# A change to a kernel

A Trainium2 kernel in raw Bass. Each change is traced through the code before it is run; then its result is given, and at the end why.

## The inputs

From the reference program:

~~~python
D_MODEL = 1024
BATCH = 1
SEQ = 1024
DEPTH = 1
DEC_BATCH = 8
DEC_SEQ = 8
PAST_LEN = 256
PAGE_SIZE = 128
ATT_WIDTH = D_MODEL // 2
SSM_WIDTH = D_MODEL - ATT_WIDTH
HEAD_DIM = 64
V_DIM = 2 * HEAD_DIM
N_HEADS = ATT_WIDTH // V_DIM
SSM_GROUP = 16
N_SSM_GROUPS = SSM_WIDTH // SSM_GROUP
SSM_STATE = 64
N_EXPERTS = 16
N_EXPERT_GROUPS = 4
EXPERTS_PER_GROUP = N_EXPERTS // N_EXPERT_GROUPS
TOP_K = 2
D_EXPERT = 512
Q_BLOCK = 128
DN_ALPHA = (2 * DEPTH) ** 0.25
DN_BETA = (8 * DEPTH) ** -0.25
LN_EPS = 1e-5
RMS_EPS = 1e-5
kernel_name = "hymba_s5_diffattn_moe_deepnorm_step"
~~~

The reference program's inputs, by name, type and shape:

~~~text
x_prompt: float32 [1, 1024, 1024]
x_sample: float32 [8, 8, 1024]
cache_k: float32 [1, 20, 128, 4, 128]
cache_v: float32 [1, 20, 128, 4, 128]
state_ssm_re: float32 [1, 8, 32, 64]
state_ssm_im: float32 [1, 8, 32, 64]
page_table: int32 [8, 2]
w_in: float32 [1, 1024, 2048]
w_out: float32 [1, 1024, 1024]
ln1_g: float32 [1, 1024]
ln1_b: float32 [1, 1024]
ln2_g: float32 [1, 1024]
ln2_b: float32 [1, 1024]
lambda_q1: float32 [1, 64]
lambda_k1: float32 [1, 64]
lambda_q2: float32 [1, 64]
lambda_k2: float32 [1, 64]
subln_g: float32 [1, 128]
ssm_lambda_re: float32 [1, 32, 64]
ssm_lambda_im: float32 [1, 32, 64]
ssm_log_dt: float32 [1, 32]
ssm_b_re: float32 [1, 32, 64, 16]
ssm_b_im: float32 [1, 32, 64, 16]
ssm_c_re: float32 [1, 32, 16, 64]
ssm_c_im: float32 [1, 32, 16, 64]
ssm_d: float32 [1, 512]
ssm_w_glu: float32 [1, 512, 512]
ssm_b_glu: float32 [1, 512]
router_w: float32 [1024, 16]
router_bias: float32 [16]
moe_w_gate: float32 [1, 16, 1024, 512]
moe_w_up: float32 [1, 16, 1024, 512]
moe_w_down: float32 [1, 16, 512, 1024]
~~~

## The kernel

This version passes the check below. Parts that the changes do not touch are left out, as marked.

~~~python
from contextlib import ExitStack
import numpy as np
import concourse.bass as bass
from concourse import mybir
F32 = mybir.dt.float32
I32 = mybir.dt.int32
F32R = mybir.dt.float32r
ALU = mybir.AluOpType
ACT = mybir.ActivationFunctionType
AX = mybir.AxisListType
P = 128
D = 1024
KD = D // P
SEQ = 1024
NB_DEC, T_DEC = 8, 8
NS = NB_DEC * T_DEC
N = SEQ + NS
QB = SEQ // P
NBLK = QB + 1
H = 4
DH = 64
W = 512
PAGE = 128
NPG = 2
PAST = NPG * PAGE
# ... lines 26 to 30 left out
PR = G // 2
E, EG = 16, 4
FE = 512
KF = FE // P
NEG = -1.0e30
EPS = 1e-5
ALPHA = 2.0 ** 0.25
LAM_INIT = 0.8 - 0.6
SLOTB = 128
NSB = (2 * N) // SLOTB + E + 3
USED_PAIRS = (2 * N) // SLOTB // 2
WCOLS = KD * FE * 2 + KF * D
# ... lines 43 to 47 left out
def rows(b):
    return P if b < QB else NS
# ... lines 50 to 53 left out
    def sem(name):
        taken.append(nc.alloc_semaphore(name))
        return taken[-1]
# ... lines 57 to 59 left out
        self.eng, self.sem, self.n = eng, sem, 0
# ... lines 61 to 64 left out
def attend(nc, io, s):
    steps = [(h, i) for h in range(H) for i in (range(QB) if h % 2 == 0 else range(QB - 1, -1, -1))]
    with ExitStack() as c:
        sb = lambda n, sh, dt=F32: c.enter_context(nc.sbuf_tensor(n, sh, dt))
        sem = semaphores(nc, c)
        bias = sb("bias", [P, H, SEQ])
        S = [[sb(f"S{k}{j}", [P, SEQ]) for j in range(2)] for k in range(2)]
# ... lines 72 to 86 left out
        scored, biased, exped = sem("scored"), sem("biased"), sem("exped")
        mixed, turned, turned_kept, summed, out_kept, squared, r_seq = (sem(n) for n in (
            "mixed", "turned", "turned_kept", "summed", "out_kept", "squared", "r_seq"))
        with nc.Block() as block:
            @block.sync
            def _(sp):
                for h in range(H):
                    sp.dma_start(s.qT[:, h, :], s.qd[:, h, :]).then_inc(q_in[h], 16)
                    sp.dma_start(bias[:, h, :], io["c_bias"][:, h, :]).then_inc(bias_in[h], 16)
# ... lines 96 to 106 left out
            def scores(pe, n):
# ... lines 108 to 111 left out
                for j in range(2):
                    if n >= 1:
                        pe.wait_ge(biased, 2 * (n - 1) + j + 1)
# ... lines 115 to 127 left out
            def values(pe, n):
# ... lines 129 to 137 left out
                last.then_inc(summed, 1)
# ... lines 139 to 164 left out
            def _(dve):
                def add_bias(n):
# ... lines 167 to 170 left out
                    for j in range(2):
# ... lines 172 to 174 left out
                        nc.vector.tensor_tensor_reduce(
                            S[n % 2][j][:, 0:nk], psS[j][:, 0:nk], bias[:, h, (QB - 1 - i) * P:], -1.0, -NEG,
                            ALU.add, ALU.min, nm[:, n, j:j + 1]).then_inc(biased, 1)
                def mix(n):
# ... lines 179 to 181 left out
                    nc.vector.reciprocal(rl[:, n, :], l[:, n, :]).then_inc(r_seq, 1)
# ... lines 183 to 190 left out
                def keep_out(n):
                    h, i = steps[n]
                    dve.wait_ge(summed, n + 1)
# ... lines 194 to 205 left out
            def square(act, n):
                h, i = steps[n]
                act.wait_ge(out_kept, n + 1)
                if n >= 1:
                    act.wait_ge(squared, n)
                nc.scalar.activation(sq[:, :], s.o[:, i, h * P:(h + 1) * P], ACT.Square,
                                     accum_out=s.ss[:, i, h:h + 1]).then_inc(squared, 1)
            @block.scalar
            def _(act):
                def exps(n):
# ... lines 216 to 219 left out
                    for j in range(2):
                        act.wait_ge(biased, 2 * n + j + 1)
                        nc.scalar.activation(Ex[n % 2][j][:, 0:nk], S[n % 2][j][:, 0:nk], ACT.Exp,
                                             scale=-1.0, bias=nm[:, n, j:j + 1], accum_out=l[:, n, j:j + 1]).then_inc(exped, 1)
                def keep_turned(n):
                    h, i = steps[n]
                    act.wait_ge(turned, n + 1)
                    if n >= 2:
                        act.wait_ge(summed, n - 1)
# ... lines 229 to 240 left out
def load_pages(sp, io, s, cache, dst, done):
    for n in range(NB_DEC * NPG):
        page = sp.value_load(s.ptab[0:1, n:n + 1], min_val=0, max_val=NPOOL - 1)
        src = io[cache][0].rearrange("n p h d -> n p (h d)")[bass.ds(page, 1), :, :]
        sp.dma_start(dst[:, n, :], src.rearrange("o p c -> p (o c)")).then_inc(done, 16)
def sample(nc, io, s):
    KC = PAST + NS
    STEP = NPG * NS + T_DEC
    with ExitStack() as c:
        sb = lambda n, sh, dt=F32: c.enter_context(nc.sbuf_tensor(n, sh, dt))
        sem = semaphores(nc, c)
# ... lines 252 to 269 left out
        def keys_of(h, b, n):
            at = halves[h % 2][b // 4] + b % 4 * PAST
            return s.raw[:, at:at + n * PAST]
        sq = keys_of(0, 0, 1)[0:NS, 0:P]
        def own_page(k, b, j):
            at = b * (NPG * NS) + j * NS
            return own[k][:, at:at + NS]
        with nc.Block() as block:
# ... lines 278 to 290 left out
            def _(pe):
# ... lines 292 to 297 left out
                def scores(h, g):
                    pe.wait_ge(m["k_kept"], 4 * h + g + 1)
                    if h >= 2 and g == 0:
                        pe.wait_ge(m["biased"], h - 1)
# ... lines 302 to 315 left out
                def values(h):
# ... lines 317 to 324 left out
                    last.then_inc(m["summed"], 1)
# ... lines 326 to 343 left out
            def _(dve):
                def add_bias(h):
# ... lines 346 to 348 left out
                    nc.vector.tensor_tensor_reduce(Ex[h % 2][:, :], psS[h % 2][:, 0:KC], bs[:, h, :], 1.0, NEG, ALU.add,
                                                   ALU.max, st[:, h, 0:1]).then_inc(m["biased"], 1)
                    dve.wait_ge(m["biased"], h + 1)
                    nc.vector.tensor_scalar(st[:, h, 1:2], st[:, h, 0:1], -1.0, None, ALU.mult).then_inc(m["negated"], 1)
                def scale(h):
                    dve.wait_ge(m["exped"], h + 1)
                    nc.vector.reciprocal(st[:, h, 3:4], st[:, h, 2:3]).then_inc(m["recip"], 1)
                    dve.wait_ge(m["recip"], h + 1)
                    dve.wait_ge(m["sg_ready"], 1)
                    nc.vector.tensor_scalar(Ex[h % 2][:, :], Ex[h % 2][:, :], st[:, h, 3:4], sg[:, 0:1], ALU.mult,
                                            ALU.mult).then_inc(m["scaled"], 1)
                def keep_pairs(h):
# ... lines 361 to 363 left out
                    if h >= 2:
                        dve.wait_ge(m["summed"], h - 1)
# ... lines 366 to 372 left out
                def put_o(h):
                    dve.wait_ge(m["summed"], h + 1)
                    nc.vector.tensor_copy(s.o[0:NS, QB, h * P:(h + 1) * P], psO[h]).then_inc(m["o_out"], 1)
# ... lines 376 to 395 left out
            def _(act):
                def keep_keys(h):
                    for g in range(4):
# ... lines 399 to 401 left out
                        nc.scalar.activation(keys_of(h, 2 * g, 2), psK[g][:, :], ACT.Copy).then_inc(m["k_kept"], 1)
                def exp(h):
                    act.wait_ge(m["negated"], h + 1)
                    nc.scalar.activation(Ex[h % 2][:, :], Ex[h % 2][:, :], ACT.Exp, bias=st[:, h, 1:2],
                                         accum_out=st[:, h, 2:3]).then_inc(m["exped"], 1)
# ... lines 407 to 414 left out
                for h in range(H):
                    act.wait_ge(m["o_out"], h + 1)
                    if h >= 1:
                        act.wait_ge(m["squared"], h)
                    nc.scalar.activation(sq, s.o[0:NS, QB, h * P:(h + 1) * P], ACT.Square,
                                         accum_out=s.ss[0:NS, QB, h:h + 1]).then_inc(m["squared"], 1)
# ... lines 421 to 440 left out
RING = 5
# ... lines 442 to 448 left out
def project_scan(nc, io, s):
# ... lines 450 to 465 left out
        return NS if tiles[i][0] in ("us", "vs") else rows(tiles[i][1]) if tiles[i][0] == "kn" else P
# ... lines 467 to 473 left out
    with ExitStack() as c:
        sb = lambda n, sh, dt=F32: c.enter_context(nc.sbuf_tensor(n, sh, dt))
        sem = semaphores(nc, c)
# ... lines 477 to 479 left out
        raw = sb("w_raw", [P, RING, W])
# ... lines 481 to 497 left out
        th, kk, rr, ra = (shared[:, 256 + 2 * PR * n:256 + 2 * PR * (n + 1)].rearrange("p (z q) -> p z q", z=2)
# ... lines 499 to 514 left out
        bank = [c.enter_context(nc.psum_tensor(f"pa{i}", [P, 512], F32)) for i in range(8)]
# ... lines 516 to 523 left out
        (par_in, e_ready, h_in, us_in, g_sent, out_sent, seq, cseq, dts, angles, exps, absd, sines, zeroed,
         a_ready, b_ready, negated, ca_ready, k_made, k_kept, vt_made, vt_kept, u_made, u_kept, us_made, us_kept, t_made,
         t_kept, v_made, v_kept, hs_ready, y_made, squared, cubed, tanhed, gelued) = (sem("sc_" + n) for n in (
# ... lines 527 to 534 left out
        def load_chunk(eng, n):
            g, k = divmod(n, KD)
            eng.dma_start(raw[:, n % RING, :], wv[:, k, w_at[g]:w_at[g] + W]).then_inc(w_in[n % RING], 16)
        with nc.Block() as block:
            @block.sync
            def _(sp):
                def load_x(b):
# ... lines 542 to 545 left out
                    sp.dma_start(xn[b % 2][0:rows(b), :], src).then_inc(x_in[b % 2], 16)
# ... lines 547 to 562 left out
                def store(i):
# ... lines 564 to 567 left out
                    if kind[0] == "us":
                        for t in range(T_DEC):
                            sp.dma_start(usd[:, :, t, :], gc(stg[t:NS:T_DEC, z % 4, :])).then_inc(sent[z % 4], 16)
# ... lines 571 to 630 left out
            def _(pe):
# ... lines 632 to 642 left out
                def tile(i):
# ... lines 644 to 647 left out
                    if kind[0] == "kn":
                        a, r = kind[1] * P, tile_rows(i)
                        pe.wait_ge(a_kept, tiles.index(("k", H - 1, span_of[kind[1]])) + 1)
# ... lines 651 to 655 left out
                    for k in range(KD):
                        if i == 0 or group_of[i - 1] != g:
                            pe.wait_ge(w_split, KD * g + k + 1)
                        def ops(a, b):
# ... lines 660 to 663 left out
                            at, n, m = spans[kind[2]]
                            some = xf[b][:, k * N:k * N + m * P].rearrange("p (t n) -> p t n", n=P)[:, :, at:at + n]
# ... lines 666 to 753 left out
            def _(pool):
# ... lines 755 to 760 left out
                def powers_of_c(k):
# ... lines 762 to 773 left out
                    pool.sem_inc(ca_ready, 1)
                def rotations(k):
# ... lines 776 to 793 left out
                    pool.sem_inc(e_ready, 1)
                for k in range(NQ):
# ... lines 796 to 800 left out
                    pool.sem_inc(negated, 1)
# ... lines 802 to 810 left out
            def _(dve):
# ... lines 812 to 836 left out
                def angles_of_a():
# ... lines 838 to 851 left out
                    dve.sem_inc(absd, 1)
                def factors():
# ... lines 854 to 858 left out
                    dve.sem_inc(a_ready, 1)
# ... lines 860 to 881 left out
                def powers_of_b(k, some):
                    q = slice(QP * k, QP * k + QP)
                    bre, bim = quarter_parts(qp[k % 2])[0:2]
                    for b in some:
# ... lines 886 to 893 left out
                        if b == 0:
                            dve.sem_inc(b_ready, 1)
# ... lines 896 to 911 left out
                def states(k):
# ... lines 913 to 934 left out
                    dve.sem_inc(hs_ready, 1)
                def gelu(k):
                    for j in range(4):
                        dve.wait_ge(squared, 4 * k + j + 1)
# ... lines 939 to 976 left out
            def _(act):
# ... lines 978 to 985 left out
                def high_w(g):
                    for k in range(KD):
# ... lines 988 to 993 left out
                        copy(wi[0][:, k, :], raw[:, n % RING, :]).then_inc(w_high, 1)
# ... lines 995 to 1042 left out
                def gelu(k):
                    for j in range(4):
                        act.wait_ge(y_made, 4 * k + j + 1)
                        nc.scalar.activation(ty[:, ycols(j), :], ybank(j), ACT.Square, scale=0.044715 ** 0.5) \
                            .then_inc(squared, 1)
# ... lines 1048 to 1055 left out
                for i in range(len(tiles)):
# ... lines 1057 to 1061 left out
                    if i == 2:
                        act.wait_ge(angles, 1)
                        nc.scalar.activation(mg[:, 0, :], ld[:, :], ACT.Exp).then_inc(exps, 1)
                        nc.scalar.activation(mg[:, 1, :], ld[:, :], ACT.Exp, scale=float(L)).then_inc(exps, 1)
# ... lines 1066 to 1094 left out
def mix(nc, io, s):
# ... lines 1096 to 1098 left out
    with ExitStack() as c:
        sb = lambda n, sh, dt=F32: c.enter_context(nc.sbuf_tensor(n, sh, dt))
        sem = semaphores(nc, c)
# ... lines 1102 to 1107 left out
        gcol = sb("gcol", [P, 1])
# ... lines 1109 to 1122 left out
        st, mv = sb("mst", [P, 2, 6]), sb("mmv", [P, 4])
        bk = [c.enter_context(nc.psum_tensor(f"pm{k}", [P, 512], F32)) for k in range(8)]
        wo_in = [sem(f"mi_wo{k}") for k in range(2)]
        w_high, w_split, a_high, a_split = (sem("mi_" + n) for n in "w_high w_split a_high a_split".split())
        (wr_in, b_in, l_in, seq, z_made, tanhed, s_made, m_made, m_used, normed, var_ready,
         rooted, turned, t_kept, l_made, l_kept, b_halved, first_in, lgt_zeroed) = (sem("mi_" + n) for n in (
            "wr b l seq z_made tanhed s_made m_made m_used normed var_ready rooted turned t_kept "
            "l_made l_kept b_halved first_in lgt_zeroed").split())
        g_in, ss_ready, ss_rooted, scaled, o_turned, o_kept = (
            sem("mi_" + n) for n in "g_in ss_ready ss_rooted scaled o_turned o_kept".split())
# ... lines 1133 to 1137 left out
        with nc.Block() as block:
            @block.sync
            def _(sp):
                sp.dma_start(gcol[:, :], io["subln_g"].rearrange("o v -> v o")).then_inc(g_in, 16)
# ... lines 1142 to 1153 left out
                sp.dma_start(s.count[:, :], io["c_count"]).then_inc(route_in, 16)
                sp.dma_start(lg[:, :], io["ln1_g"].to_broadcast([P, D])).then_inc(l_in, 16)
                sp.dma_start(lb[:, :], io["ln1_b"].to_broadcast([P, D])).then_inc(l_in, 16)
# ... lines 1157 to 1161 left out
                sp.dma_start(s.raw[:, slice(*PIECES[0])], expert_weights(io, 0, 0)).then_inc(first_in, 16)
# ... lines 1163 to 1165 left out
                sp.dma_start(s.raw[:, slice(*PIECES[1])], expert_weights(io, 0, 1)).then_inc(first_in, 16)
                for b in range(NBLK):
# ... lines 1168 to 1171 left out
                    if b + 2 < NBLK:
# ... lines 1173 to 1175 left out
                        sp.dma_start(xn[b % 2][0:rows(b + 2), :], src).then_inc(x_in[b % 2], 16)
# ... lines 1177 to 1256 left out
            def _(dve):
# ... lines 1258 to 1286 left out
                for i, (k, n) in enumerate(glu):
# ... lines 1288 to 1293 left out
                    if i < KD:
                        dve.wait_ge(w_high, i + 1)
                        nc.vector.tensor_tensor(wo[1][:, i, :], rr[i % 2][:, :], wo[0][:, i, :].bitcast(F32),
                                                ALU.subtract).then_inc(w_split, 1)
# ... lines 1298 to 1305 left out
                nc.vector.memset(s.lgt[:, QB, :], 0.0).then_inc(lgt_zeroed, 1)
                dve.wait_ge(l_in, 32)
                for b in range(NBLK):
# ... lines 1309 to 1320 left out
                    def root(ap, b=b):
                        dve.sem_inc(var_ready, 1)
                        dve.wait_ge(rooted, b + 1)
                    x = rr[b % 2][0:r, :]
                    layer_norm(ch, nc, x, x, lg, lb, st, mv, root).then_inc(normed, 1)
# ... lines 1326 to 1329 left out
            def _(act):
                def keep_o(b):
                    r = rows(b)
                    act.wait_ge(o_turned, b + 1)
                    nc.scalar.activation(s.aT[:, :, b * P:b * P + r],
                                         bk[4 + b % 2][:, :].rearrange("p (h t) -> p h t", h=H)[:, :, 0:r],
                                         ACT.Copy, scale=gcol[:, 0:1]).then_inc(o_kept, 1)
# ... lines 1337 to 1350 left out
                nc.scalar.activation(rs[:, :], rs[:, :], ACT.Sqrt).then_inc(ss_rooted, 1)
                act.wait_ge(b_halved, 1)
                for i, (k, n) in enumerate(glu):
# ... lines 1354 to 1359 left out
                    if i < NBLK:
                        if i == 0:
                            act.wait_ge(seq, 3)
                        keep_o(i)
                    if i < KD:
                        act.wait_ge(wo_in[i % 2], 16 * (i // 2 + 1))
                        nc.scalar.activation(wo[0][:, i, :], rr[i % 2][:, :], ACT.Copy).then_inc(w_high, 1)
# ... lines 1367 to 1374 left out
                def keep_logits(b):
# ... lines 1376 to 1379 left out
                    func, scale = (ACT.Copy, 1.0) if b < QB - 1 else (ACT.Tanh, 0.5)
                    nc.scalar.activation(s.lgt[0:r, b, :], bk[6 + b % 2][0:r, 0:E], func, scale=scale).then_inc(l_kept, 1)
                for b in range(NBLK):
                    r = rows(b)
                    act.wait_ge(var_ready, b + 1)
                    nc.scalar.activation(mv[0:r, 2:3], mv[0:r, 2:3], ACT.Sqrt).then_inc(rooted, 1)
# ... lines 1386 to 1388 left out
                    if b == QB:
                        act.wait_ge(l_kept, QB - 1)
# ... lines 1391 to 1399 left out
WIDE = (NSB + 2) // 2 * 2
# ... lines 1401 to 1404 left out
def route(nc, io, s):
    with ExitStack() as c:
        sb = lambda n, sh, dt=F32: c.enter_context(nc.sbuf_tensor(n, sh, dt))
        sem = semaphores(nc, c)
        rb, before, tok, count = s.rb, s.before, s.tok, s.count
# ... lines 1410 to 1434 left out
        held = c.enter_context(nc.psum_tensor("ps_held", [P, 3, WIDE], F32))
        (seq, ones_set, m_ready, counted, holds_ready, same_ready, placed, held_ready, idx_ready) = (
            sem("ro_" + n) for n in "seq ones m_ready counted holds same placed held idx".split())
        parts = [slice(a, a + 6) for a in range(0, 2 * NBLK, 6)]
        with nc.Block() as block:
            @block.scalar
            def _(act):
                for i in range(2):
                    for n in range(4):
                        at = quarter(i, n)
                        nc.scalar.activation(s.whi[:, at], s.raw[:, at], ACT.Copy)
                act.wait_ge(s.x_turned, 1)
                nc.scalar.activation(s.x_hi[:, :], s.psX[:, :], ACT.Copy).then_inc(s.x_kept, 1)
            @block.gpsimd
            def _(pool):
                nc.gpsimd.memset(ones[:, :], 1.0).then_inc(ones_set, 1)
                pool.wait_ge(held_ready, 1)
                for j in range(2):
                    nc.gpsimd.tensor_copy(s.idxc[j][:, :], s.held[:, j:j + 1]).then_inc(idx_ready, 1)
# ... lines 1454 to 1480 left out
            def _(dve):
# ... lines 1482 to 1506 left out
                ch(nc.vector.memset(fg[NS:P, QB, :], 0.0))
                flat_g = fg[:, :, :].rearrange("p b g -> p (b g)")
                ch(tt(by_group(M), by_group(M), wide(flat_g, EG), ALU.mult))
                dve.sem_inc(m_ready, 1)
                ch(tt(A(gate), A(sc), A(M), ALU.mult))
                ch(nc.vector.tensor_reduce(ws[:, :], A(gate), AX.X, ALU.add))
                ch(nc.vector.memset(ws[NS:P, QB:NBLK], 1.0))
                ch(nc.vector.reciprocal(ws[:, :], ws[:, :]))
# ... lines 1515 to 1517 left out
                ts(pad_row[:, :], tok[:, 0:1], float(N), None, ALU.add)
# ... lines 1519 to 1526 left out
                tt(A(slot), upto[:, :, :].rearrange("p e b -> p b e"), of_block, ALU.subtract)
                ch(ts(nb[:, :], nb[:, :], MAGIC, None, ALU.add))
                ch(ts(nb[:, :], nb[:, :], MAGIC, None, ALU.subtract))
                ch(tt(A(slot), A(slot), ahead_in, ALU.add))
                ch(nc.vector.tensor_tensor_scan(end[:, :], ones[:, 0:E], nb[:, :], 0.0, ALU.mult, ALU.add))
                ch(tt(beg[:, :], end[:, :], nb[:, :], ALU.subtract))
                ch(ts(beg[:, :], beg[:, :], float(SLOTB), None, ALU.mult))
# ... lines 1534 to 1537 left out
                tt(sa[:, :], sa[:, :], sz[:, :], ALU.subtract)
                ch(tt(A(eq), A(lo), wide(sz[:, :], E), ALU.is_equal))
                ts(blk[:, 0, :], sa[:, :], 1.0 / SLOTB, 0.5 / SLOTB - 0.5, ALU.mult, ALU.add)
                ch(ts(blk[:, 1, :], sz[:, :], 1.0 / SLOTB, 0.5 / SLOTB - 0.5, ALU.mult, ALU.add))
                tt(A(other), A(M), A(eq), ALU.subtract)
                ch(ts(A(blk), A(blk), MAGIC, None, ALU.add))
                tt(A(eq), A(gate), A(eq), ALU.mult)
                ch(ts(A(blk), A(blk), MAGIC, None, ALU.subtract))
                tt(A(other), A(gate), A(other), ALU.mult)
                stt(place[:, 0, :], blk[:, 0, :], -float(SLOTB), sa[:, :], ALU.mult, ALU.add)
                ch(stt(place[:, 1, :], blk[:, 1, :], -float(SLOTB), sz[:, :], ALU.mult, ALU.add))
# ... lines 1549 to 1551 left out
                tt(A(hot), mid(count[:, 0:WIDE], 2 * NBLK), wide(flat(blk), WIDE), ALU.is_equal)
                ch(nc.vector.tensor_copy(A(ghi), A(gates)))
                ch(tt(A(glo), A(gates), ghi[:, :, :].bitcast(F32), ALU.subtract))
# ... lines 1555 to 1557 left out
                for some in parts:
                    tt(same[:, some, :], mid(count[:, :], some.stop - some.start), wide(flat(place)[:, some], P),
                       ALU.is_equal).then_inc(same_ready, 1)
# ... lines 1561 to 1565 left out
                ch(ts(w0[:, 0:E], w0[:, 0:E], ne[:, 0:1], None, ALU.subtract))
                ch(tt(A(past), wide(count[0:1, 0:NSB + 1], E), mid(far[:, :], NSB + 1), ALU.is_ge))
                dve.wait_ge(placed, 1)
                ch(ts(padded[:, :], held[:, 0, 0:NSB + 1], 0.0, pad_row[:, 0:1], ALU.is_equal, ALU.mult))
                stt(s.held[:, 0:NSB + 1], held[:, 0, 0:NSB + 1], -1.0, padded[:, :], ALU.add, ALU.add).then_inc(held_ready, 1)
                nc.vector.tensor_reduce(eb[:, :], A(past), AX.X, ALU.add)
                ch(tt(among[:, :, :], wide(count[0:1, 0:E], E), mid(w0[:, 0:E], E), ALU.is_gt))
                nc.vector.tensor_copy(s.slot_gate[:, :], held[:, 1, 0:NSB + 1])
# ... lines 1574 to 1576 left out
                ts(s.order[:, :], es[:, :], E - 1.0, None, ALU.min)
                nc.vector.tensor_copy(s.wtab[:, 1, :], eb[:, :])
                ts(s.wtab[:, 0, :], eb[:, :], 1.0, ne[:, 0:1], ALU.add, ALU.subtract)
                nc.vector.memset(new[:, 0:1], 1.0)
                ch(tt(new[:, 1:], eb[:, 1:], eb[:, 0:NSB], ALU.subtract))
                tt(s.slot_gate[:, :], s.slot_gate[:, :], held[:, 2, 0:NSB + 1], ALU.add)
                nc.vector.tensor_copy(s.wtab[:, 2, :], new[:, :])
                ts(es[:, :], count[0:1, 0:E], ne[:, 0:1], w0[:, 0:1], ALU.add, ALU.min)
                ch(ts(nb[:, 0:1], end[:, E - 1:E], 0.5, -0.25, ALU.mult, ALU.add))
                ts(s.slot_gate[:, :], s.slot_gate[:, :], 1.0 / ALPHA, None, ALU.mult)
                ts(s.split_by[:, :], es[:, :], 4.0, None, ALU.mult)
                ch(ts(nb[:, 0:1], nb[:, 0:1], MAGIC, None, ALU.add))
                ch(ts(w0[:, :], eb[:, :], top[:, :], None, ALU.is_lt))
# ... lines 1590 to 1597 stand in the diff
def experts(nc, io, s):
    with ExitStack() as c:
        sb = lambda n, sh, dt=F32: c.enter_context(nc.sbuf_tensor(n, sh, dt))
        sem = semaphores(nc, c)
        whi, wlo = s.whi, sb("wlo", [P, WCOLS], F32R)
        idxc, xg, gathered = s.idxc, s.xg, s.gathered
        xs = [[sb(f"exs{j}{i}", [P, D], F32R) if i + j else s.x_hi for i in range(2)] for j in range(2)]
        hs = [[sb(f"ehs{j}{i}", [P, FE], F32R) for i in range(2)] for j in range(2)]
        yb = [sb(f"eyb{j}", [P, D]) for j in range(2)]
        th = [sb(f"eth{j}", [P, FE]) for j in range(2)]
        hh = [sb(f"ehh{j}", [P, FE]) for j in range(2)]
# ... lines 1609 to 1616 stand in the diff
        x_turned, x_kept = s.x_turned, s.x_kept
        (idx_kept, x_split, g_made, gu_made, tanhed, halfway, act_done, h_turned, h_kept, h_split,
         y_made, y_kept) = (sem("ex_" + n) for n in "idx_kept x_split g_made gu_made tanhed halfway "
                            "act_done h_turned h_kept h_split y_made y_kept".split())
        hi_made = [sem(f"ex_hi{i}") for i in range(3)]
        lo_made = [sem(f"ex_lo{i}") for i in range(3)]
# ... lines 1623 to 1633 stand in the diff
            block(0, 0, 1)
            def pair(bb):
                block(2 * bb + 1, 1, bb + 2)
                block(2 * bb + 2, 0, bb + 2)
            pair(0)
            pair(1)
            with eng.Fori(2, NSB // 2 - 2) as bb:
                with eng.If(bb <= more):
                    pair(bb)
            return more
        def from_block(b, n):
            return type(b) is not int or b >= n
        def entry(eng, row, b, lo, hi):
            return eng.value_load(s.wtab[0:1, row, bass.ds(b, 1)], min_val=lo, max_val=hi)
        with nc.Block() as block:
            @block.sync
            def _(sp):
                for i in range(2):
                    sp.sem_inc(w_in[i], 16)
                sp.dma_start(s.lg2[:, :], io["ln2_g"].to_broadcast([P, D])).then_inc(l_in, 16)
                sp.dma_start(s.lb2[:, :], io["ln2_b"].to_broadcast([P, D])).then_inc(l_in, 16)
                with sp.Fori(1, E) as r:
                    e = sp.value_load(s.order[0:1, bass.ds(r, 1)], min_val=0, max_val=E - 1)
                    free = sp.value_load(s.split_by[0:1, bass.ds(r, 1)], min_val=4, max_val=4 * E + 4)
                    for i in range(2):
                        sp.wait_ge(w_in[i], 16 * r)
                        sp.wait_ge(lo_made[i], free)
                        sp.dma_start(s.raw[:, slice(*PIECES[i])], expert_weights(io, e, i)).then_inc(w_in[i], 16)
# ... lines 1662 to 1671 stand in the diff
                    sp.wait_ge(biased, b + 1)
                    dst = io["y_prompt"][0, b * P:(b + 1) * P, :] if b < QB else io["y_sample"].rearrange("b t d -> (b t) d")
                    sp.dma_start(dst, z[b][0:r, :]).then_inc(o_out, 16)
                sp.wait_ge(o_out, 16 * NBLK)
            @block.gpsimd
            def _(pool):
                def gather(b, j):
                    nc.gpsimd.tensor_copy(idxc[j][:, :], s.held[:, bass.ds(b, 1)]).then_inc(idx_kept, 1)
                    pool.wait_ge(idx_kept, b + 1)
                    pool.sem_inc(gather_next, 1)
                    pool.wait_ge(idx_kept, 1)
                    nc.gpsimd.indirect_dma_start(xg[j][:, :], None, s.x1d,
                                                 bass.IndirectOffsetOnAxis(ap=idxc[j][:, 0:1], axis=0)) \
                        .then_inc(gathered[j], 16)
                def add_rows(b, j):
                    if from_block(b, 1):
                        pool.wait_ge(added, 16 * b)
                    nc.gpsimd.tensor_copy(gcol[:, :], s.slot_gate[:, bass.ds(b, 1)]).then_inc(slots_kept, 1)
                    nc.gpsimd.tensor_copy(idxs[:, :], s.held[:, bass.ds(b, 1)]).then_inc(slots_kept, 1)
                    pool.wait_ge(slots_kept, 2 * b + 2)
                    pool.wait_ge(y_kept, b + 1)
                    pool.sem_inc(add_next, 1)
                    pool.wait_ge(slots_kept, 2)
                    nc.gpsimd.indirect_dma_start(s.acc, bass.IndirectOffsetOnAxis(ap=idxs[:, 0:1], axis=0),
                                                 yb[j][:, :], None, compute_op=ALU.add).then_inc(added, 16)
                pool.sem_inc(idx_kept, 2)
                def block_(b, j, loads):
                    pool.wait_ge(x_turned, b + 1)
                    gather(b + 2, j)
# ... lines 1701 to 1711 stand in the diff
                    pe.wait_ge(gathered[j], 16 * loads)
                    xv = xg[j][:, :].rearrange("t (p k) -> t k p", k=KD)
                    for k in range(KD):
                        last = pe.transpose(psX[:, k * P:(k + 1) * P], xv[:, k, :], s.ident[:, :])
                    last.then_inc(x_turned, 1)
                def product(out, x, steps, at, wait_for=None):
                    for k in range(steps):
                        if wait_for is not None and k % (steps // 4) == 0:
                            wait_for(k // (steps // 4))
                        hi, lo = (part[:, k * P:(k + 1) * P] for part in x)
                        w_hi, w_lo = (part[:, at(k):at(k) + 512] for part in (whi, wlo))
                        pe.matmul(out, hi, w_hi, start=(k == 0), stop=False)
# ... lines 1724 to 1726 left out
                def gate_up(b, j):
                    done = 4 * entry(pe, 1, b, 1, E) + 1
                    pe.wait_ge(x_split, b + 1)
                    if from_block(b, 1):
                        pe.wait_ge(act_done, b)
                    product(psG[:, :], xs[j], KD, lambda k: GATE_AT + k * FE,
                            lambda c: pe.wait_ge(lo_made[0], done + c)).then_inc(g_made, 1)
                    product(psU[:, :], xs[j], KD, lambda k: UP_AT + k * FE,
                            lambda c: pe.wait_ge(lo_made[1], done + c)).then_inc(gu_made, 1)
                def turn_h(b, j):
# ... lines 1737 to 1739 left out
                    hv = hh[j][:, :].rearrange("t (p k) -> t k p", k=KF)
                    for k in range(KF):
                        last = pe.transpose(psH[:, k * P:(k + 1) * P], hv[:, k, :], s.ident[:, :])
                    last.then_inc(h_turned, 1)
                def down(b, j):
                    done = 4 * entry(pe, 1, b, 1, E) + 1
                    pe.wait_ge(h_split, b + 1)
                    if from_block(b, 1):
                        pe.wait_ge(y_kept, b)
                    for half in range(2):
                        last = product(psY[:, half * 512:half * 512 + 512], hs[j], KF,
                                       lambda k: DOWN_AT + k * D + half * 512,
                                       (lambda c: pe.wait_ge(lo_made[2], done + c)) if half == 0 else None)
                    last.then_inc(y_made, 1)
                def block_(b, j, loads):
                    gate_up(b, j)
                    pe.wait_ge(x_split, b + 1)
                    turn_x(b + 1, 1 - j, loads)
                    if from_block(b, 1):
                        down(b - 1, 1 - j)
# ... lines 1760 to 1765 stand in the diff
                    act.wait_ge(w_in[i], 16 * entry(act, 0, b, 1, E))
                    if after is not None:
                        act.wait_ge(*after)
                    for c in range(4):
                        at = quarter(i, c)
                        nc.scalar.activation(whi[:, at], s.raw[:, at], ACT.Copy).then_inc(hi_made[i], 1)
                def keep_x(b, j):
                    act.wait_ge(x_turned, b + 1)
                    if from_block(b, 2):
                        act.wait_ge(gu_made, b - 1)
                    nc.scalar.activation(xs[j][0][:, :], psX[:, :], ACT.Copy).then_inc(x_kept, 1)
                def keep_h(b, j):
# ... lines 1778 to 1780 left out
                    nc.scalar.activation(hs[j][0][:, :], psH[:, :], ACT.Copy).then_inc(h_kept, 1)
                def keep_y(b, j):
                    act.wait_ge(y_made, b + 1)
                    act.wait_ge(slots_kept, 2 * b + 2)
                    nc.scalar.activation(yb[j][:, :], psY[:, :], ACT.Copy, scale=gcol[:, 0:1]).then_inc(y_kept, 1)
                def load_down(r):
                    e = act.value_load(s.order[0:1, bass.ds(r, 1)], min_val=0, max_val=E - 1)
                    act.dma_start(s.raw[:, slice(*PIECES[2])], expert_weights(io, e, 2)).then_inc(w_in[2], 16)
                for i in range(3):
                    act.sem_inc(hi_made[i], 4)
                load_down(0)
                with act.If(entry(act, 0, 0, 1, E) > 1):
                    for i in range(2):
                        act.wait_ge(w_in[i], 32)
                        for c in range(4):
                            at = quarter(i, c)
                            nc.scalar.activation(whi[:, at], s.raw[:, at], ACT.Copy).then_inc(again, 1)
# ... lines 1798 to 1800 left out
                for i in range(2):
                    act.sem_inc(hi_made[i], 4)
                def block_(b, j, loads):
                    new = entry(act, 2, b + 1, 0, 1)
# ... lines 1805 to 1809 left out
                    nc.scalar.activation(th[j][:, :], psG[:, :], ACT.Tanh, scale=0.5).then_inc(tanhed, 1)
                    if from_block(b, 1):
                        with act.If(entry(act, 3, b - 1, 0, 1) > 0):
                            r, count = entry(act, 0, b - 1, 1, E - 1), entry(act, 1, b - 1, 1, E)
                            act.wait_ge(lo_made[2], 4 * count + 4)
                            load_down(r)
                    keep_x(b + 1, 1 - j)
                    with act.If(new > 0):
                        high(b + 1, 1, (gu_made, b + 1))
                    if from_block(b, 1):
                        keep_y(b - 1, 1 - j)
                    keep_h(b, j)
                    if from_block(b, 1):
                        new = entry(act, 2, b, 0, 1)
                        with act.If(new > 0):
                            high(b, 2, (y_made, b))
# ... lines 1826 to 1854 stand in the diff
                    before = 4 * entry(dve, 1, b, 1, E)
                    for c in range(4):
                        at = quarter(i, c)
                        dve.wait_ge(hi_made[i], before + c + 1)
                        nc.vector.tensor_tensor(wlo[:, at], s.raw[:, at], whi[:, at].bitcast(F32), ALU.subtract) \
                            .then_inc(lo_made[i], 1)
                def low_x(b, j):
                    dve.wait_ge(x_kept, b + 1)
                    nc.vector.tensor_tensor(xs[j][1][:, :], psX[:, :], xs[j][0][:, :].bitcast(F32), ALU.subtract) \
                        .then_inc(x_split, 1)
                for i in range(3):
                    dve.sem_inc(lo_made[i], 4)
# ... lines 1867 to 1869 left out
                def block_(b, j, loads):
                    new = entry(dve, 2, b + 1, 0, 1)
# ... lines 1872 to 1874 left out
                    nc.vector.scalar_tensor_tensor(th[j][:, :], th[j][:, :], 1.0, psG[:, :], ALU.add, ALU.mult) \
# ... lines 1876 to 1879 left out
                        dve.wait_ge(h_turned, b - 1)
                    nc.vector.scalar_tensor_tensor(hh[j][:, :], th[j][:, :], 0.5, psU[:, :], ALU.mult, ALU.mult) \
                        .then_inc(act_done, 1)
                    low_x(b + 1, 1 - j)
                    with dve.If(new > 0):
                        low(b + 1, 1)
                    dve.wait_ge(h_kept, b + 1)
                    nc.vector.tensor_tensor(hs[j][1][:, :], psH[:, :], hs[j][0][:, :].bitcast(F32), ALU.subtract) \
                        .then_inc(h_split, 1)
                    if from_block(b, 1):
                        new = entry(dve, 2, b, 0, 1)
                        with dve.If(new > 0):
# ... lines 1892 to 1942 stand in the diff
    dist = np.arange(P)[:, None] - (np.arange(SEQ)[None, :] - (SEQ - P))
    bias = np.where(dist[:, None, :] >= 0, -slope[None, :, None] * dist[:, None, :], NEG)
    r = np.arange(P)
    seq, t = (r % NS) // T_DEC, r % T_DEC
    past = PAST + t[:, None] - np.arange(PAST)[None, :]
    new = t[:, None] - (np.arange(NS) % T_DEC)[None, :]
    same = seq[:, None] == (np.arange(NS) // T_DEC)[None, :]
    dist_s = np.concatenate([past, np.where(same, new, -1)], 1)
    bias_s = np.where(dist_s[:, None, :] >= 0, -slope[None, :, None] * dist_s[:, None, :], NEG)
    two = np.concatenate([np.eye(NS), np.eye(NS)], 0)
    sel = np.stack([r < NS, r >= NS], 1).astype(np.float32)
    f = lambda a: np.ascontiguousarray(a, dtype=np.float32)
    before = r[:, None] < r[None, :]
    tok = np.arange(NBLK)[None, :] * P + r[:, None] + 1
    tok = np.tile(np.where(tok <= N, tok, 0), (1, 2))
    return {"c_before": f(before), "c_tok": f(tok), "c_count": f(np.tile(r, (P, 1))),
            "c_ident": ident, "c_bias": f(bias),
# ... lines 1960 to 1981 left out
    for ch in range(GC):
# ... lines 1983 to 1987 left out
def program(nc, io):
    s = Stage()
    with ExitStack() as c:
        sb = lambda n, sh, dt=F32: c.enter_context(nc.sbuf_tensor(n, sh, dt))
        s.identz = sb("identz", [P, 2 * P])
        s.ident = s.identz[:, 0:P]
        s.lgt = sb("lgt", [P, NBLK, E])
        s.slot_gate = sb("slot_gate", [P, NSB + 1])
        s.wtab = sb("wtab", [1, 4, NSB + 1], I32)
        s.order = sb("order", [1, E], I32)
        s.split_by = sb("split_by", [1, E], I32)
        s.held = sb("held", [P, NSB + 2], I32)
        s.more_pairs = sb("more_pairs", [1, 1], I32)
        s.x1d = nc.dram_tensor("x1d", [N + SLOTB, D], F32).ap()
        s.acc = nc.dram_tensor("acc", [N + SLOTB, D], F32).ap()
# ... lines 2003 to 2006 left out
        with ExitStack() as w:
            with ExitStack() as m:
                sm = lambda n, sh, dt=F32: m.enter_context(nc.sbuf_tensor(n, sh, dt))
# ... lines 2010 to 2015 left out
                s.raw = w.enter_context(nc.sbuf_tensor("raw", [P, WCOLS], F32, side="right"))
                s.o = s.raw[:, 0:V_AT].rearrange("p (b c) -> p b c", b=NBLK)
                s.v = s.raw[:, V_AT:2 * V_AT].rearrange("p (b c) -> p b c", b=NBLK)
                s.wg = s.raw[:, WG_AT:WG_AT + W // P * W].rearrange("p (k n) -> p k n", k=W // P)
                attention(nc, io, s)
                right = lambda n, sh, dt=F32: w.enter_context(nc.sbuf_tensor(n, sh, dt, side="right"))
                s.rb, s.before = right("rb", [P, E]), right("before", [P, P])
                s.tok, s.count = right("tok", [P, 2 * NBLK]), right("count", [P, P])
                mix(nc, io, s)
                s.idxc = [right(f"idxc{j}", [P, 1], I32) for j in range(2)]
                s.xg = [right(f"xg{j}", [P, D]) for j in range(2)]
# ... lines 2027 to 2031 left out
                s.psX = w.enter_context(nc.psum_tensor("psX", [P, D], F32))
                s.x_turned, s.x_kept = gather_sem("x_turned"), gather_sem("x_kept")
                route(nc, io, s)
            s.lg2, s.lb2 = sb("lg2", [P, D]), sb("lb2", [P, D])
# ... lines 2036 to 2038 left out
        sb = lambda n, sh, dt=F32: c.enter_context(nc.sbuf_tensor(n, sh, dt))
# ... lines 2040 to 2072 left out
~~~

## The check

Each version is built for the chip and then run in the instruction-level simulator with its race detector on. The run must end, and the outputs must be finite and agree with the reference within bounds. A version can fail by a data race, a semaphore race, a deadlock, NaN or inf, wrong values, a read of memory that it has not written, or a refusal by the build. The simulator fills memory that was never written with NaN and refuses most reads of bytes that still belong to an earlier tile.

## Change 1, to the kernel above

~~~diff
--- before.py
+++ after.py
@@ -1590,8 +1590,6 @@
                 tt(s.wtab[:, 3, :], new[:, :], w0[:, :], ALU.mult)
                 ch(ts(nb[:, 0:1], nb[:, 0:1], MAGIC, None, ALU.subtract))
                 ch(ts(s.more_pairs[:, 0:1], nb[0:1, 0:1], 1.0, None, ALU.subtract))
-TOGETHER = ((0,), (1,), (2, 3), (4, 5), (6, 7, 8))
-ACT_STATS = (2, 3, 4, 5, 6, 7)
 def expert_weights(io, e, i):
     v = io[("moe_w_gate", "moe_w_up", "moe_w_down")[i]][0].rearrange("e (p k) f -> e p (k f)", p=P)
     return v[bass.ds(e, 1), :, :].rearrange("o p n -> p (o n)")
@@ -1609,8 +1607,8 @@
         idxs, gcol = sb("idxs", [P, 1], I32), sb("egate", [P, 1])
         all_sent, gather_next, l_in = sem("ex_all_sent"), sem("ex_gather_next"), sem("ex_l_in")
         slots_kept, added, add_next = sem("ex_slots_kept"), sem("ex_added"), sem("ex_add_next")
-        psG = c.enter_context(nc.psum_tensor("psG", [P, FE], F32))
-        psU = c.enter_context(nc.psum_tensor("psU", [P, FE], F32))
+        psGU = c.enter_context(nc.psum_tensor("psGU", [P, 2 * FE], F32))
+        psG, psU = psGU[:, 0:FE], psGU[:, FE:2 * FE]
         psY = c.enter_context(nc.psum_tensor("psY", [P, D], F32))
         psX = s.psX
         psH = c.enter_context(nc.psum_tensor("psH", [P, FE], F32))
@@ -1623,11 +1621,15 @@
         w_in = [sem(f"ex_w{i}") for i in range(3)]
         again = sem("ex_again")
         z = [s.raw[:, b * D:(b + 1) * D] for b in range(NBLK)]
-        cst, mv = sb("cst", [P, 2, 6]), sb("cmv", [P, NBLK, 5])
-        warm = sb("warm", [P, 1])
-        mean, var, rstd, part = (mv[:, :, k] for k in range(4))
-        all_added, loads_in, cseq, mean_made, act_var, var_ready, rooted, weighted, biased, o_out = (
-            sem("co_" + n) for n in "all_added loads_in seq mean act_var var rooted weighted biased o_out".split())
+        warm, tokf = sb("warm", [P, 1]), sb("tokf", [P, 1])
+        mv = sb("cmv", [P, 3, NBLK])
+        mean, var, rstd = (mv[:, k, :] for k in range(3))
+        eps = sb("ceps", [P, 1])
+        pick8 = sb("pick8", [P, NS])
+        pick = [u[:, k * P:(k + 1) * P] for u in (th[1], hh[1]) for k in range(4)] + [pick8[:, :]]
+        zp = [psX, psGU, psY]
+        others_added, loads_in, cseq, mean_made, squared, picked, formed, rooted, weighted, biased, o_out = (
+            sem("co_" + n) for n in "added loads_in seq mean squared picked formed rooted weighted biased o_out".split())
         z_in = [sem(f"co_z{b}") for b in range(NBLK)]
         def over_blocks(eng, block):
             more = eng.value_load(s.more_pairs[0:1, 0:1], min_val=USED_PAIRS - 1, max_val=NSB // 2 - 3)
@@ -1662,10 +1664,16 @@
                 sp.wait_ge(l_in, 32)
                 for i in range(2):
                     sp.wait_ge(w_in[i], 16 * E)
-                sp.wait_ge(loads_in, 1)
-                sp.wait_ge(all_added, 1)
+                more = sp.value_load(s.more_pairs[0:1, 0:1], min_val=USED_PAIRS - 1, max_val=NSB // 2 - 3)
+                done = 4 * entry(sp, 1, 2 * more + 2, 1, E) + 4
+                for i in range(2):
+                    sp.wait_ge(lo_made[i], done)
+                sp.wait_ge(others_added, 1)
                 for b in range(NBLK):
                     r = rows(b)
+                    if b == QB:
+                        sp.wait_ge(loads_in, 1)
+                        sp.wait_ge(lo_made[2], done)
                     sp.dma_start(z[b][0:r, :], s.acc[b * P:b * P + r, :]).then_inc(z_in[b], 16)
                 for b in range(NBLK):
                     r = rows(b)
@@ -1701,11 +1709,12 @@
                     if from_block(b, 1):
                         add_rows(b - 1, 1 - j)
                 more = over_blocks(pool, block_)
-                add_rows(2 * more + 2, 0)
-                pool.wait_ge(added, 32 * more + 48)
+                pool.wait_ge(added, 32 * more + 32)
+                nc.gpsimd.tensor_copy(gcol[:, :], s.slot_gate[:, bass.ds(2 * more + 2, 1)]).then_inc(slots_kept, 1)
+                nc.gpsimd.tensor_copy(idxs[:, :], s.held[:, bass.ds(2 * more + 2, 1)]).then_inc(slots_kept, 1)
+                pool.sem_inc(others_added, 1)
                 pool.wait_ge(gathered[0], 16 * more + 48)
                 pool.wait_ge(gathered[1], 16 * more + 32)
-                pool.sem_inc(all_added, 1)
             @block.tensor
             def _(pe):
                 def turn_x(b, j, loads):
@@ -1760,6 +1769,31 @@
                     turn_h(b, j)
                 more = over_blocks(pe, block_)
                 down(2 * more + 2, 0)
+                def kept_rows(b):
+                    r = rows(b)
+                    pe.wait_ge(z_in[b], 16)
+                    if b >= 3:
+                        pe.wait_ge(weighted, b - 2)
+                        pe.wait_ge(squared, b - 2)
+                    for a in (0, 512):
+                        pe.matmul(zp[b % 3][0:r, a:a + 512], s.ident[0:r, 0:r], z[b][0:r, a:a + 512],
+                                  start=True, stop=False)
+                def last_rows(b):
+                    r = rows(b)
+                    for a in (0, 512):
+                        last = pe.matmul(zp[b % 3][0:r, a:a + 512], pick[b][:, 0:r], yb[0][:, a:a + 512],
+                                         start=False, stop=True)
+                    last.then_inc(formed, 1)
+                pe.wait_ge(x_split, 2 * more + 4)
+                kept_rows(0)
+                kept_rows(1)
+                pe.wait_ge(y_kept, 2 * more + 3)
+                pe.wait_ge(picked, NBLK)
+                last_rows(0)
+                last_rows(1)
+                for b in range(2, NBLK):
+                    kept_rows(b)
+                    last_rows(b)
             @block.scalar
             def _(act):
                 def high(b, i, after=None):
@@ -1826,29 +1860,25 @@
                     else:
                         high(0, 2)
                 more = over_blocks(act, block_)
-                keep_y(2 * more + 2, 0)
                 loads = entry(act, 0, NSB, 1, E)
                 act.wait_ge(w_in[2], 16 * loads)
                 act.sem_inc(loads_in, 1)
-                nc.scalar.activation(warm[:, :], gcol[:, :], ACT.Sqrt)
-                def act_stats(b):
-                    act.wait_ge(z_in[b], 16)
-                    junk = yb[1][:, :]
-                    n = ACT_STATS.index(b) + 1
-                    if n > 1:
-                        act.wait_ge(act_var, n - 1)
-                    nc.scalar.activation(junk, z[b][:, :], ACT.Copy, scale=-1.0 / (32 * D), accum_out=part[:, b:b + 1]) \
-                        .then_inc(mean_made, 1)
-                    act.wait_ge(mean_made, n)
-                    nc.scalar.activation(junk, z[b][:, :], ACT.Square, scale=1.0 / 32, bias=part[:, b:b + 1],
-                                         accum_out=var[:, b:b + 1]).then_inc(act_var, 1)
-                for g, some in enumerate(TOGETHER):
-                    for b in some:
-                        if b in ACT_STATS:
-                            act_stats(b)
-                    at = slice(some[0], some[-1] + 1)
-                    act.wait_ge(var_ready, g + 1)
-                    nc.scalar.activation(var[:, at], var[:, at], ACT.Sqrt).then_inc(rooted, 1)
+                nc.scalar.activation(warm[:, :], s.ident[:, 0:1], ACT.Sqrt)
+                keep_y(2 * more + 2, 0)
+                junk = yb[1]
+                for b in range(NBLK):
+                    r = rows(b)
+                    act.wait_ge(formed, b + 1)
+                    nc.scalar.activation(junk[0:r, :], zp[b % 3][0:r, :], ACT.Copy, scale=-1.0 / D,
+                                         accum_out=mean[0:r, b:b + 1]).then_inc(mean_made, 1)
+                    act.wait_ge(mean_made, b + 1)
+                    nc.scalar.activation(junk[0:r, :], zp[b % 3][0:r, :], ACT.Square, bias=mean[0:r, b:b + 1],
+                                         accum_out=var[0:r, b:b + 1]).then_inc(squared, 1)
+                    act.wait_ge(squared, b + 1)
+                    if b == 0:
+                        act.wait_ge(cseq, 1)
+                    nc.scalar.activation(var[0:r, b:b + 1], var[0:r, b:b + 1], ACT.Sqrt, scale=1.0 / D,
+                                         bias=eps[0:r, 0:1]).then_inc(rooted, 1)
             @block.vector
             def _(dve):
                 def low(b, i):
@@ -1892,51 +1922,32 @@
                             low(b, 2)
                     else:
                         low(0, 2)
-                over_blocks(dve, block_)
+                more = over_blocks(dve, block_)
                 ch = Chain(dve, cseq)
-                ch(nc.vector.memset(mv[:, QB, :], 1.0))
-                def stats(b):
-                    r = rows(b)
-                    dve.wait_ge(z_in[b], 16)
-                    nc.vector.bn_stats(cst[0:r, 0, :], z[b][0:r, 0:512])
-                    ch(nc.vector.bn_stats(cst[0:r, 1, :], z[b][0:r, 512:D]))
-                    ch(nc.vector.bn_aggr(mv[0:r, b, 0:2], cst[0:r, :, :].rearrange("p a b -> p (a b)")))
-                def guard(g):
-                    some = TOGETHER[g]
-                    at = slice(some[0], some[-1] + 1)
-                    mine = [b for b in some if b in ACT_STATS]
-                    if mine:
-                        dve.wait_ge(act_var, ACT_STATS.index(mine[-1]) + 1)
-                    nc.vector.tensor_scalar(var[:, at], var[:, at], EPS / ALPHA ** 2, None, ALU.add).then_inc(var_ready, 1)
-                    if mine:
-                        of = slice(mine[0], mine[-1] + 1)
-                        ch(nc.vector.tensor_scalar(mean[:, of], part[:, of], -32.0, None, ALU.mult))
-                def turn_root(g):
-                    some = TOGETHER[g]
-                    at = slice(some[0], some[-1] + 1)
-                    dve.wait_ge(rooted, g + 1)
-                    ch(nc.vector.reciprocal(rstd[:, at], var[:, at]))
-                def normalise(b):
-                    r = rows(b)
-                    zb = z[b][0:r, :]
-                    nc.vector.scalar_tensor_tensor(zb, zb, mean[0:r, b:b + 1], s.lg2[0:r, :], ALU.subtract, ALU.mult)                         .then_inc(weighted, 1)
+                ch(nc.vector.memset(eps[:, :], EPS / ALPHA ** 2))
+                dve.wait_ge(slots_kept, 4 * more + 6)
+                ch(nc.vector.tensor_copy(tokf[:, :], idxs[:, :]))
+                for b in range(NBLK):
+                    r = rows(b)
+                    nc.vector.tensor_scalar(pick[b][:, 0:r], s.count[:, 0:r], tokf[:, 0:1], -float(b * P),
+                                            ALU.subtract, ALU.is_equal).then_inc(picked, 1)
+                def weigh(b):
+                    r = rows(b)
+                    dve.wait_ge(mean_made, b + 1)
+                    nc.vector.scalar_tensor_tensor(z[b][0:r, :], zp[b % 3][0:r, :], mean[0:r, b:b + 1], s.lg2[0:r, :],
+                                                   ALU.add, ALU.mult).then_inc(weighted, 1)
+                def scale(b):
+                    r = rows(b)
+                    dve.wait_ge(rooted, b + 1)
+                    ch(nc.vector.reciprocal(rstd[0:r, b:b + 1], var[0:r, b:b + 1]))
                     dve.wait_ge(weighted, b + 1)
-                    nc.vector.scalar_tensor_tensor(zb, zb, rstd[0:r, b:b + 1], s.lb2[0:r, :], ALU.mult, ALU.add)                         .then_inc(biased, 1)
-                stats(0)
-                guard(0)
-                stats(1)
-                turn_root(0)
-                guard(1)
-                normalise(0)
-                turn_root(1)
-                normalise(1)
-                for g in range(2, len(TOGETHER)):
-                    if g == len(TOGETHER) - 1:
-                        stats(QB)
-                    guard(g)
-                    turn_root(g)
-                    for b in TOGETHER[g]:
-                        normalise(b)
+                    nc.vector.scalar_tensor_tensor(z[b][0:r, :], z[b][0:r, :], rstd[0:r, b:b + 1], s.lb2[0:r, :],
+                                                   ALU.mult, ALU.add).then_inc(biased, 1)
+                for b in range(NBLK):
+                    weigh(b)
+                    if b > 0:
+                        scale(b - 1)
+                scale(NBLK - 1)
 def constants():
     ident = np.eye(P, dtype=np.float32)
     slope = 2.0 ** (-8.0 * np.arange(1, H + 1, dtype=np.float32) / H)
~~~

### Trace

1. The hunks in order.
- `TOGETHER` and `ACT_STATS` go.
- psG and psU become the two halves of `psGU`, two banks.
- `warm`, `tokf`, `cmv` as [P,3,9], `ceps` and `pick8` replace the old statistics tiles. `pick` aliases th[1], hh[1] and pick8; `zp` is [psX, psGU, psY]. The co_ semaphores are renamed, with one more.
- SP waits for lo_made[0..1], `others_added`, then for b = 8 `loads_in` and lo_made[2].
- Pool no longer scatters the last block; it only fills gcol and idxs.
- PE gains kept_rows and last_rows.
- ACT moves `keep_y`, and does Copy, Square and Sqrt per row block.
- DVE builds picks, then weigh and scale.

2. PSUM and SBUF amounts. psX 2, psGU 2, psY 2 and psH 1 bank make 7, as before. Each 512-column fp32 matmul stays in one bank. SBUF loses 48 + 180 + 4 bytes and gains 4 + 4 + 108 + 4 + 256, about 144 more. That growth is small.

3. Is the skipped scatter fully replaced? over_blocks runs block 0, then pairs up to 2*more+2. Pool's block_ adds row sets 0 to 2*more+1, which is 2*more+2 DMAs, or 32*more+32 counts. `pool.wait_ge(added, 32 * more + 32)` is exactly the full amount, so no partial completion can meet it. The remaining set 2*more+2 must come from PE. `count - tokf == -b*P` marks column j where idx equals b*128+j, so `matmul(pick[b], yb[0])` puts row p of yb at its token. For b = 0 the immediate is -0.0, equal to 0. Padding indices come from `pad_row` = tok + N, less 1, so they are at least 1088; the last tile covers only 1024..1087. They select nothing.

4. slots_kept. Blocks 0 to 2*more+1 give 4*more+4, and the two tail copies give 4*more+6. `keep_y(2*more+2)` waits for 2*(2*more+2)+2 = 4*more+6, and DVE waits for the same number. Can the tail copies overwrite gcol or idxs in use? The last scatter was issued after y_kept 2*more+2 and read idxs; `added` at its full value covers both. The same chain frees yb[0] for keep_y and yb[1] for junk.

5. SP overwriting raw. z[0..7] take columns 0..8191, z[8] takes 8192..9215. WCOLS is 12288; the definition of PIECES is left out, but gate and up weights are 4096 columns each. lo_made starts with 4 and PE's last wait for a block is 4*eb+1+3, equal to `done` = 4*eb+4. For eb = 1 that is 8. DVE's low follows ACT's high through hi_made, so reaching `done` means both have read raw. Weight loads themselves are covered by w_in at 16*E.
Could the last block's prefetch split yet another expert? The last block is T-1 or T for T used blocks, by `0.5, -0.25` and rounding: T = 5 gives more = 1 and last block 4; T = 6 gives more = 2 and last block 6. A new expert at T or later would have to own a block past the end. The line that builds `far` is left out, so nothing printed shows such a case. For z[8], `loads_in` and lo_made[2] stand before the DMA.

6. PE over old PSUM data. psX: the last low_x is x number 2*more+3, raising x_split to 2*more+4; the wait has this number, and DVE's read follows ACT's x_kept. psGU: block 2*more+2's tanh read precedes DVE's gate product, which precedes act_done and then h_split; down(2*more+2) waits for h_split 2*more+3. psY: kept_rows(2) comes after y_kept 2*more+3. For b = 3, `weighted >= 1` and `squared >= 1` free psX from both readers of b = 0; for b = 8 the waits are 6, covering b = 5.

7. Accumulation flags. kept_rows opens both banks with start=True, and last_rows adds with start=False. Between kept_rows(0) and last_rows(0) only psGU is opened, so no bits of psX are cleared. At b = 8 both write partitions 0..63, two whole quadrants. Operands are all F32 from SBUF, identity [64,64] against z[8][0:64], pick [128,64] against yb[0]. No unwritten row of z is read.

8. The picks. th[1] and hh[1] yield eight 128-column slices, pick8 the ninth. hh[1]'s last transposes are of block 2*more+1; DVE has waited for h_kept 2*more+3 before the tail. tokf is chained before use. `picked` reaches 9 = NBLK. s.count was loaded by `s.count[:, :]` in mix and is allocated beside raw and xg, which experts uses too.

9. Deadlock? z_in[0] needs others_added, which needs y_kept up to 2*more+2, produced inside ACT's blocks. ACT's tail waits for w_in[2], whose DMAs it has already issued, then keep_y waits for y_made and Pool's copies. PE ran down before kept_rows(0). z_in[8] needs, besides what z_in[0] needs, loads_in and a split made in the blocks. The stores wait after all loads. No cycle appears.

10. Statistics. Copy with -1/D accumulates -mean; Square with that bias gives the sum of squares; Sqrt with scale 1/D and eps gives the root. weigh uses ALU.add with the negated mean, right in sign. `eps` is covered by `cseq >= 1`; junk, mean and var reuse is separated by mean_made and squared. All slices are 0:r, so unused cmv rows stay unread. lg2 and lb2 are ordered through SP's l_in wait, z_in and formed. z[b] is rewritten by DVE only after formed, hence after PE read it.

11. ACT against DVE on zp. After mean_made b+1, ACT issues Square on zp[b%3] and DVE issues weigh on the same tile. Nothing orders these two reads. They change no bytes, so as a memory race they are harmless. The Trainium skill's PSUM page, however, says that two engines on one bank and quadrant collide on the chip, reads against reads included, and may return wrong data. Whether the simulator's detector reports two reads is not stated. The printed parts of the old kernel always put a semaphore between such readers (`x_kept` before low_x, `tanhed`), though for data reasons. This stays open and is the main risk of B.

12. Weighing. Counts, sums, aliases and operand kinds close; table warm-up from `s.ident` is finite. The riskiest new write, z over raw, closes with `sp.wait_ge(lo_made[i], done)`; the unclosed point is the concurrent read of one PSUM tile, real on hardware but not a conflicting access in memory contents. The forecast is a pass, with B as the alternative.

Verdict before the run: it passes the check (chance of passing: 73 in 100).

### Result

The version failed with a data race.

~~~text
PsumBankConflict: PSUM bank conflict (core 0): Activation READ(psX) and the earlier DVE READ(psX) both use PSUM bank 0, partitions 0-31, and nothing orders them: the earlier instruction is DVE instruction #1331 and engine Activation is only synchronized with DVE instructions through #1330.
Prior Instruction I-11365 : DVE TensorScalarPtr wait:S[co_mean]>=1 out=[dt.float32@raw_set:[[12288, 128], [1, 1024]]] in=[dt.float32@psX_set:[[1024, 128], [1, 1024]], dt.float32@cmv_set:[[27, 128], [1, 1]], dt.float32@lg2_set:[[1024, 128], [1, 1024]]] op0=AluOpType.add reverse0=False op1=AluOpType.mult reverse1=False apply_transpose=False is_tensor_scalar_addr=False is_scalar_tensor_tensor=True is_tensor_tensor_scan=False negate_second_output=False  update:S[co_weighted]++1
Current Instruction I-10317 : ACT Activation wait:S[co_mean]>=1 out=[dt.float32@eyb1_set:[[1024, 128], [1, 1024]], dt.float32@cmv_set+9:[[27, 128], [1, 1]]] in=[dt.float32@psX_set:[[1024, 128], [1, 1024]], dt.float32@cmv_set:[[27, 128], [1, 1]], 1, 0] func=ActivationFunctionType.Square  update:S[co_squared]++1
~~~

## Trying a fix

Step 11 found this. For b = 0, DVE #1331 (`weigh`) and ACT's `Square` both read psX, bank 0, after only `co_mean` >= 1. `weigh` must wait for `squared`, which follows `mean_made`; that one line covers all nine row blocks on psX, psGU and psY.

~~~diff
--- before.py
+++ after.py
@@ -1934,5 +1934,5 @@
                 def weigh(b):
                     r = rows(b)
-                    dve.wait_ge(mean_made, b + 1)
+                    dve.wait_ge(squared, b + 1)
                     nc.vector.scalar_tensor_tensor(z[b][0:r, :], zp[b % 3][0:r, :], mean[0:r, b:b + 1], s.lg2[0:r, :],
                                                    ALU.add, ALU.mult).then_inc(weighted, 1)
~~~

`Square` completes before `weigh` starts, and its own wait on `mean_made` carries the mean to DVE. ACT's next PSUM read is the following tile, in other banks; PE reuses a tile only after `weighted` and `squared`. ACT never waits for `weigh` of the same b, so no cycle appears. What remains is a hidden second fault: the pick product multiplies padding rows of yb[0] by zero, so these must be finite, which rests on left-out lines. Chance of passing: 86 in 100.

The patched version passed the check.

The run confirms that the wait on `squared` removes the reported conflict and that the other row blocks raise none; the patched version was not run on a chip. The patch cures the fault. It gives up the overlap of Square and `weigh` on the same tile. The opposite order, an ACT wait for `weighted` at b + 1 before Square, is another place to mend. The outputs were finite, so the forecast's worry about padding rows did not show.

## Why change 1 failed

The deciding rule is in the Trainium skill's PSUM page: accesses of two engines to one bank and quadrant must be ordered, reads against reads included. Before the change both engines took the statistics from `z[b]` in SBUF, where no PSUM bank was shared.

A chip would be harmed when the reads overlap: that page measures `PSUM_COLLISION` and mostly wrong data for ACT and DVE reads of one bank.

The trace in hindsight. Step 11 found the exact pair, kept it as the main risk, and still did not let it decide the verdict. The forecast of a pass rested on PSUM being treated like ordinary memory, where these two reads would not conflict. The check as printed does not name PSUM bank conflicts, but the page that the trace cited counts reads against reads. That rule, with the single `mean_made` value that releases both engines, was the ground for forecasting a failure. Step 12 named the concurrent read as the unclosed point, but set it aside as "not a conflicting access in memory contents".

Step 6 holds: its waits for `b >= 3` order PE after both readers. They put no order between the readers themselves, which is what the patched version adds.

To carry over. When a change makes two engines access one PSUM bank, check that every pair of their accesses to the same bank and quadrant is ordered, two reads included; one increment that releases both is not an order.
